# A change to a kernel

A Trainium2 kernel in raw Bass. Each change is traced through the code before it is run; then its result is given, and at the end why.

## The inputs

From the reference program:

~~~python
D_MODEL = 1024
BATCH = 1
SEQ = 512
DEPTH = 2
N_EVEN = (DEPTH + 1) // 2
N_ODD = DEPTH // 2
NORM_EPS = 1e-6
D_FF = 4 * D_MODEL
LRU_WIDTH = D_MODEL // 2
LRU_BLOCKS = 8
LRU_BLOCK = LRU_WIDTH // LRU_BLOCKS
CONV_WIDTH = 4
LRU_C = 8.0
RWKV_WIDTH = D_MODEL // 2
RWKV_HEAD = 64
RWKV_HEADS = RWKV_WIDTH // RWKV_HEAD
DECAY_LORA = 64
AAA_LORA = 64
GATE_LORA = 128
RWKV_LN_EPS = 64e-5
RWKV_COLS = 3 * RWKV_WIDTH + DECAY_LORA + AAA_LORA + GATE_LORA
AB_IN = 2 * LRU_WIDTH + RWKV_COLS
RET_HEADS = 4
RET_QK = D_MODEL
RET_V = 2 * D_MODEL
RET_DK = RET_QK // RET_HEADS
RET_DV = RET_V // RET_HEADS
RET_CHUNK = 128
RET_EPS = 1e-6
ROPE_BASE = 10000.0
RET_IN = 2 * RET_QK + 2 * RET_V
kernel_name = "hybrid_rglru_rwkv7_retention_trunk"
~~~

The reference program's inputs, by name, type and shape:

~~~text
x: float32 [1, 512, 1024]
norm_mix_pre: float32 [2, 1024]
norm_mix_post: float32 [2, 1024]
norm_ffn_pre: float32 [2, 1024]
norm_ffn_post: float32 [2, 1024]
ffn_w_in: float32 [2, 1024, 4096]
ffn_w_out: float32 [2, 4096, 1024]
ab_w_in: float32 [1, 1024, 2816]
ab_w_out: float32 [1, 1024, 1024]
lru_conv_w: float32 [1, 4, 512]
lru_conv_b: float32 [1, 512]
lru_wa: float32 [1, 8, 64, 64]
lru_ba: float32 [1, 512]
lru_wx: float32 [1, 8, 64, 64]
lru_bx: float32 [1, 512]
lru_lambda: float32 [1, 512]
rwkv_mu: float32 [1, 1792]
rwkv_w0: float32 [1, 512]
rwkv_w2: float32 [1, 64, 512]
rwkv_a0: float32 [1, 512]
rwkv_a2: float32 [1, 64, 512]
rwkv_g2: float32 [1, 128, 512]
rwkv_k_k: float32 [1, 512]
rwkv_k_a: float32 [1, 512]
rwkv_r_k: float32 [1, 512]
rwkv_ln_w: float32 [1, 512]
rwkv_ln_b: float32 [1, 512]
ret_w_in: float32 [1, 1024, 6144]
ret_w_out: float32 [1, 2048, 1024]
~~~

## The kernel

This version passes the check below. Parts that the changes do not touch are left out, as marked.

~~~python
from contextlib import ExitStack
import numpy as np
import concourse.bass as bass
from concourse import mybir
F32 = mybir.dt.float32
F32R = mybir.dt.float32r
ALU = mybir.AluOpType
ACT = mybir.ActivationFunctionType
P = 128
D = 1024
T = 512
KT = D // P
TT = T // P
FF = 4 * D
# ... lines 15 to 27 left out
def in_chunk(pair):
    return 4 * pair if pair else 1
def out_chunk(pair):
    return 7 + 4 * pair if pair + 1 < PAIRS else 16
AG_CHUNKS = [in_chunk(pair) + 2 for pair in range(PAIRS)]
# ... lines 33 to 106 left out
class Count:
# ... lines 108 to 112 left out
    def now(self, b):
        return self.n[b]
def trunk_kernel(nc, x, weights, pairs, vectors, const, ret_const, last_gain, out):
    with ExitStack() as ctx:
# ... lines 117 to 119 left out
        def S(name):
            name = SERIES_OF.get(name, (name,))[0]
            if name not in sems:
                sems[name] = ctx.enter_context(nc.semaphore(name))
            return sems[name]
# ... lines 125 to 132 left out
        fT = nc.alloc_sbuf_tensor_at("fT", [P, TT, D], F32, offset=f_at)
# ... lines 134 to 174 left out
        yH, yL = ([ab(f"{n}{i}", [2, T], F32R) for i in range(2)] for n in ("yH", "yL"))
# ... lines 176 to 186 left out
        S_low, gain_row = ffn("S_low", [4, 4, HALF], F32R), ffn("gain_row", D)
# ... lines 188 to 193 left out
        S_both = nc.alloc_sbuf_tensor_at("S_both", [P, 4, HALF], F32, offset=ffn.at - 4 * D)
        uT = nc.alloc_sbuf_tensor_at("uT", [P, TT, D], F32, offset=start)
# ... lines 196 to 249 left out
        def pv(q, pair):
            return pp[pair % 2][:, q:q + 1]
# ... lines 252 to 315 left out
        def chunk_ready(pe, c):
            pe.wait_ge(S("w_lo"), c + 1)
        def wtile(c, row, col, width):
            o = row * width + col
            return WH[c % RING][:, o:o + P], WL[c % RING][:, o:o + P]
        def columns(c, j, rows=KT, width=2 * P):
            return [wtile(c, k, j * P, width) for k in range(rows)]
        def units(pe, use, banks, ws, xs, left=0, tile_ready=None, part=None):
            for b in banks if part is None or part[0] == 0 else ():
                n = use.next(b)
                if n > 1:
                    pe.wait_ge(S(f"acc_free{b}"), n - 1)
            for k, (xh, xl) in enumerate(xs):
                if part is not None and not part[0] <= k < part[1]:
                    continue
                if tile_ready:
                    tile_ready(k)
                for b, w in zip(banks, ws):
                    wh, wl = w[k]
                    first = k == (part[0] if part else 0) and b == banks[0]
                    mm = pe.matmul(bank[b][:], wh, xh, start=(k == 0), stop=False)
                    if first and left > 0:
                        mm.then_inc(S("chunk_left"), 1)
                    mm = pe.matmul(bank[b][:], wh, xl, start=False, stop=False)
                    if first and left > 1:
                        mm.then_inc(S("chunk_left"), 1)
                    mm = pe.matmul(bank[b][:], wl, xh, start=False, stop=(k == len(xs) - 1))
                    if k == len(xs) - 1:
                        mm.then_inc(S(f"acc_full{b}"), 1)
# ... lines 345 to 395 left out
        def post_norm_pe(pe, use, m):
            chunk_ready(pe, NEXT[m])
# ... lines 398 to 411 left out
        def first_products(pe, use, m, banks, c):
            chunk_ready(pe, c + 1)
# ... lines 414 to 437 left out
        def x_tiles(pe, m):
            def tile_ready(kt):
                pe.wait_ge(S("x_hi"), x_count(m, kt))
                pe.wait_ge(S("x_lo"), x_count(m, kt))
            return tile_ready
# ... lines 443 to 445 left out
        def post_root_act(act, m):
            act.wait_ge(S("post_sums"), m + 1)
            if m == 1:
                nc.scalar.activation(post_root, bank[4][:, 0:TT], ACT.Sqrt, scale=1.0 / D).then_inc(S("post_root"), 1)
            else:
                nc.scalar.activation(post_root, bank[4][:, 0:TT], ACT.Sqrt, bias=epsc[:, 0:1],
                                     scale=1.0 / D).then_inc(S("post_root"), 1)
# ... lines 453 to 479 left out
        def mlp_floor_act(act, m, layer):
            act.wait_ge(S("pre_sums"), m + 1)
            act.wait_ge(S("eps"), 4)
            to = MLP_SCALE ** 2 * (EPS if layer else EPS * D) ** 0.5
            nc.scalar.activation(pre_root, bank[7][:, 0:TT], ACT.Square, bias=epsc[:, 3 + layer:4 + layer],
                                 scale=to / D).then_inc(S("pre_root"), 1)
        def pre_tiles_act(act, use, m, layer, kind, c):
# ... lines 487 to 491 left out
            for i, kt in enumerate(ORDER):
                h_is_ready(act, m - 1, i)
                if kt == 0:
                    act.wait_ge(S(f"acc_full{done}"), use.now(done))
# ... lines 496 to 500 left out
        def pre_root_act(act, m):
            act.wait_ge(S("pre_sums"), m + 1)
            nc.scalar.activation(pre_root, bank[4][:, 0:TT], ACT.Sqrt, bias=epsc[:, 0:1],
                                 scale=1.0 / D).then_inc(S("pre_root"), 1)
# ... lines 505 to 566 left out
        def combine(dve, use, m):
            for b in range(2):
                term = TERM_BANKS[m][b]
                dve.wait_ge(S(f"acc_free{term}"), use.now(term))
                dve.wait_ge(S(f"acc_full{b}"), use.now(b) + 1)
                nc.vector.tensor_tensor(bank[b][:], bank[b][:], terms[:, b, :], ALU.add).then_inc(S("combined"), 1)
        def add_to_f(dve, use, b, m, first):
            n = use.next(b)
            dve.wait_ge(S(f"acc_full{b}"), n)
            if first:
                nc.vector.tensor_copy(f[:, m, :], bank[b][:]).then_inc(S(f"acc_free{b}"), 1)
            else:
                nc.vector.tensor_tensor(f[:, m, :], f[:, m, :], bank[b][:], ALU.add).then_inc(S(f"acc_free{b}"), 1)
# ... lines 580 to 590 left out
        def out_by_token_pe(pe, use, c, done):
            for n, banks in enumerate(TOKEN_BANKS):
# ... lines 593 to 596 left out
                for half in range(2):
                    cj = c + 4 + 2 * n + half
                    chunk_ready(pe, cj)
# ... lines 600 to 613 left out
        def out_by_token_act(act, use, c, q):
            for n, banks in enumerate(TOKEN_BANKS):
                split_hi(act, c + 6 + 2 * n)
                for t, b in enumerate(banks):
                    u = use.next(b)
                    if q == QUARTERS - 1:
# ... lines 620 to 624 left out
                        if n:
                            act.wait_ge(S("token_sum"), t + 1)
                            act.wait_ge(S("pre_root"), PAIRS)
                            nc.scalar.activation(post_root[:, t:t + 1], squares[:, 2, t:t + 1], ACT.Sqrt,
                                                 bias=pre_root[:, t:t + 1], scale=1.0 / D).then_inc(S("token_root"), 1)
                    if t == 1:
                        split_hi(act, c + 7 + 2 * n)
        def out_by_token_dve(dve, use, c, q):
            def part(x, t, n):
                return x[:, t, n * T:(n + 1) * T]
            def stored(t, n, ks=((0, 4),)):
                dve.wait_ge(S("token_rstd"), t + 1)
                dve.wait_ge(S("token_term"), n * TT + t + 1)
                for k0, k1 in ks:
                    u, at = part(uT, t, n).rearrange("p (k c) -> p k c", c=P)[:, k0:k1, :], hT[t][:, 4 * n + k0:4 * n + k1, :]
                    nc.vector.scalar_tensor_tensor(at, u, post_rstd[:, t:t + 1], at, ALU.mult, ALU.add).then_inc(S("out_ready"), 1)
            for n, banks in enumerate(TOKEN_BANKS):
                split_lo(dve, c + 6 + 2 * n)
                for t, b in enumerate(banks):
                    u = use.next(b)
                    dve.wait_ge(S(f"acc_full{b}"), u)
                    if q == 0:
                        nc.vector.tensor_copy(part(fT, t, n), bank[b][:]).then_inc(S(f"acc_free{b}"), 1)
                    else:
                        nc.vector.tensor_tensor(part(fT, t, n), part(fT, t, n), bank[b][:],
                                                ALU.add).then_inc(S(f"acc_free{b}"), 1)
                    if q == QUARTERS - 1:
                        dve.wait_ge(S("gain_loaded"), 16)
                        dve.wait_ge(S(f"acc_free{b}"), u)
                        nc.vector.tensor_tensor(part(uT, t, n), part(fT, t, n), gain_row[:, n * T:(n + 1) * T],
# ... lines 655 to 683 left out
        def seven_pe(pe, use, c, q, done):
            for i, banks in enumerate(SEVEN_BANKS):
                ci = c + 4 + i
                chunk_ready(pe, ci)
# ... lines 688 to 706 left out
        def seven_by_feature_pe(pe, use, c, q, done):
            for i, banks in enumerate(SEVEN_BANKS):
                ci = c + 4 + i
                chunk_ready(pe, ci)
                for n, b in enumerate(banks):
# ... lines 712 to 714 left out
                    for o in range(2):
                        to, j = bank[b][:, o * HALF:(o + 1) * HALF], 2 * n + o
                        for k, (xh, xl) in enumerate(blocks_of(slice(0, HALF))[i]):
                            if j == 0:
                                block_ready(pe, i, k, q, done)
                            wh, wl = wtile(ci, k, j * P, T)
# ... lines 721 to 814 left out
        def ffn_pe(pe, use, c0, m, layer):
            for q in range(QUARTERS):
# ... lines 817 to 820 left out
                for j in range(0, 8 if layer or q < SEVEN else 16, 2):
# ... lines 822 to 827 left out
                    if q == 0 and j == 4:
                        pe.wait_ge(S("half_lo"), HALVES[m, 2])
                        units(pe, use, [ffn_bank(q, j)], [columns(cj, 0)], X, 2, part=(0, 4))
                        chunk_ready(pe, cj)
                        units(pe, use, [ffn_bank(q, j)], [columns(cj, 0)], X, 0, part=(4, KT))
                        units(pe, use, [ffn_bank(q, j + 1)], [columns(cj, 1)], X)
                        continue
                    chunk_ready(pe, cj)
                    for k in range(2):
                        units(pe, use, [ffn_bank(q, j + k)], [columns(cj, k)], X if j < 8 else A, 1 - k,
# ... lines 838 to 840 left out
                        if layer and q == 1 and j < 4 and k:
                            for t in (j, j + 1):
                                if t >= 2:
                                    pe.wait_ge(S("h_by_token"), 2 * t - 2)
                                else:
                                    for b in (4 + 2 * t, 5 + 2 * t):
                                        pe.wait_ge(S(f"acc_free{b}"), use.now(b))
# ... lines 848 to 907 left out
        def ffn_dve(dve, use, c0, m, layer):
            for q in range(QUARTERS):
# ... lines 910 to 916 left out
                for j in range(8 if layer or seven else 16):
# ... lines 918 to 947 left out
                    else:
                        for tokens in range(2):
                            after_added(dve, layer, tokens, (j - 8) // 4, (j - 8) % 4 // 2)
                        add_to_f(dve, use, b, j - 8, q == 0)
# ... lines 952 to 967 left out
        def in_bank(name, pair):
            if pair == 0 and name in ("k", "r"):
                return 2 if name == "k" else 7
            return 1 if name in ("r", "v") else 0
        def in_unit(pe, use, name, pair, part=(0, KT)):
            k, half = UNITS[name]
            c = in_chunk(pair) + k
            new = name in ("k", "ax", "ag")
            if new and part[0] == 0 and c != 1:
                chunk_ready(pe, c)
            units(pe, use, [in_bank(name, pair)], [columns(c, half, KT, P if name == "ag" else 2 * P)], X,
                  1 if new and part[0] == 0 and (name != "k" or pair == 0) else 0, part=part)
        def in_evac(dve, use, name, pair):
            b = in_bank(name, pair)
            n = use.next(b)
            dve.wait_ge(S(f"acc_full{b}"), n)
            if pair:
                dve.wait_ge(*nth({"r": "r_mixed", "k": "k_mixed", "v": "v_mixed", "ax": "lru_in",
                                  "ag": "ya_ready"}[name], pair))
# ... lines 987 to 1005 left out
                rows, cols = ROWS[j], slice((2 * i + par) * C, (2 * i + par + 1) * C)
                mm = pe.matmul(two_sums(pr, j, par, i), lhsT[rows, cols], rhs[rows, :, cols], start=True, stop=True)
            mm.then_inc(S(signal), 1)
        def two_turned(pe, pr, lhsT, rhs, signal):
            for i, par, j in CH:
                rows, cols = ROWS[j], square(par, i)
                mm = pe.matmul(two_sums(pr, j, par, i), lhsT[rows, cols], rhs[rows, :, cols], start=True, stop=True)
            mm.then_inc(S(signal), 1)
        def by_token(pe, b, vector, signal):
            for i in range(NCH // 2):
                mm = pe.transpose(bank[b][:, i * P:(i + 1) * P], vector[:, i * P:(i + 1) * P], eye)
            mm.then_inc(S(signal), 1)
        def centred_by_token(pe, b, vector, signal):
            for i in range(NCH // 2):
                mm = pe.matmul(bank[b][:, i * P:(i + 1) * P], vector[:, i * P:(i + 1) * P], centre, start=True, stop=True)
            mm.then_inc(S(signal), 1)
        def vectors_to_n(pe, b, lhsT, rhs, signal):
            for i, par, j in CH:
                rows, cols = ROWS[j], slice((2 * i + par) * C, (2 * i + par + 1) * C)
                mm = pe.matmul(bank[b][rows, square(par, i)], lhsT[rows, cols], rhs[rows, cols], start=True, stop=True)
            mm.then_inc(S(signal), 1)
        def turned(pe, pr, lhsT, rhs, signal):
            for i, par, j in CH:
                rows, cols = ROWS[j], square(par, i)
                mm = pe.matmul(bank[2 * pr + j][ROWS[par], i * C:(i + 1) * C], lhsT[rows, cols], rhs[rows, cols],
                               start=True, stop=True)
            mm.then_inc(S(signal), 1)
        def kept(pe, b, lhsT, rhs, signal):
            for i, par, j in CH:
                rows, cols = ROWS[j], square(par, i)
                mm = pe.matmul(bank[b][rows, cols], lhsT[rows, cols], rhs[rows, cols], start=True, stop=True)
            mm.then_inc(S(signal), 1)
        def of_twin(pr, w=0):
            return twin[pr][:].rearrange("p (b x) -> p b x", b=2)[:, :, w * T // 2:(w + 1) * T // 2]
        def halves(t):
            return t[:].rearrange("p (b x) -> p b x", b=2)
        def blocks_of_twin(pr, w=0):
            return twin[pr][:].rearrange("p (b x t) -> p b x t", b=2, t=C)[:, :, w * NCH // 2:(w + 1) * NCH // 2, :]
        def blocks(t):
            return t[:].rearrange("p (b i t) -> p b i t", b=2, t=C)
        def by_parity(t):
            return t[:].rearrange("p (i b t) -> p b i t", b=2, t=C)
        def table4(k):
            return cst[:, k:k + C][:, None, None, :].to_broadcast([P, 2, NCH // 2, C])
        def head_sums(pe, b, src, signal):
            for t in range(TT):
                mm = pe.matmul(bank[b][:, 2 * t:2 * t + 2], src[:, t * P:(t + 1) * P], head1,
                               start=(t == 0), stop=(t == TT - 1), skip_group_check=True)
            mm.then_inc(S(signal), 1)
        def head_spread(pe, b, src, signal):
            for t in range(TT):
                for j, rows in enumerate(ROWS):
                    mm = pe.matmul(bank[b][rows, t * P:(t + 1) * P],
                                   src[:, 2 * t + j:2 * t + j + 1].to_broadcast([P, C]), eye,
                                   start=True, stop=True)
# ... lines 1061 to 1067 stand in the diff
            return ready
        def out_units(pe, use, pair, ms=range(KT)):
            c = out_chunk(pair)
            if 0 in ms:
                chunk_ready(pe, c)
            y = pair % 2
            ws = [[wtile(c, k, m * P, D) for k in range(2)] for m in range(KT)]
            ys = [(yH[y][:, k, :], yL[y][:, k, :]) for k in range(2)]
            if pair == LAST:
                units(pe, use, [out_bank(m, pair) for m in range(4)], ws[:4], ys, 1, y_tile(pe, pair))
            for m in ms:
                if pair < LAST or m >= 4:
                    units(pe, use, [out_bank(m, pair)], [ws[m]], ys, 1 if m == 0 and pair < LAST - 1 else 0,
                          y_tile(pe, pair) if m == 0 else None)
        def front_pe(pe, use, p):
            def need(*names):
                for name in names:
                    pe.wait_ge(*nth(name, p + 1))
            def was(*names):
                for name in names:
                    pe.wait_ge(*nth(name, p))
            def low_ranks():
                w = pp[p % 2]
                pe.wait_ge(S(f"pp_loaded{p % 2}"), 16 * (p // 2) + 16)
                pe.matmul(bank[3][:], w[0:C, P_W2A2:P_W2A2 + P], lora[0:C, :], start=True, stop=True).then_inc(S("lin_w"), 1)
                pe.matmul(bank[4][:], w[C:P, P_W2A2:P_W2A2 + P], lora[C:P, :], start=True, stop=True).then_inc(S("lin_a"), 1)
            if p == PAIRS:
                out_units(pe, use, LAST - 1, (0, 1, 2))
                was("yc_sq", "ys")
                head_sums(pe, 6, ARK, "y_var")
# ... lines 1098 to 1104 stand in the diff
            if p == 0:
                pe.wait_ge(S("half_lo"), 2)
                in_unit(pe, use, "k", 0, (0, 4))
                chunk_ready(pe, 1)
                in_unit(pe, use, "k", 0, (4, KT))
                in_unit(pe, use, "r", 0, (0, 4))
                pe.wait_ge(S("lora_ready"), 1)
                low_ranks()
                in_unit(pe, use, "r", 0, (4, KT))
                need("kk_sq")
                head_sums(pe, 6, W[7], "kk_sum")
                in_unit(pe, use, "ax", 0, (0, 3))
                need("kk_inv")
                head_spread(pe, 5, kkinv, "kk_spread")
                in_unit(pe, use, "ax", 0, (3, KT))
            else:
                low_ranks()
                in_unit(pe, use, "k", p, (0, 3))
                was("yc_sq", "ys")
                head_sums(pe, 6, ARK, "y_var")
                in_unit(pe, use, "k", p, (3, KT))
                was("ln_inv")
                head_spread(pe, 7, lninv, "ln_spread")
            if p:
                in_unit(pe, use, "r", p, (0, 4))
                need("kk_sq")
                head_sums(pe, 6, W[7], "kk_sum")
                in_unit(pe, use, "r", p, (4, KT))
                need("kk_inv")
                head_spread(pe, 5, kkinv, "kk_spread")
                in_unit(pe, use, "ax", p)
            need("rk_ready")
            if p:
                was("yn")
            pe.matmul(bank[7][:], heads, W[3][:], start=True, stop=True).then_inc(S("rk_sum"), 1)
            pe.wait_ge(S("lora_ready"), 2)
            pe.matmul(bank[2][:], pp[p % 2][:, P_G2:P_G2 + P], gate_in[:], start=True, stop=True).then_inc(S("lin_g"), 1)
            in_unit(pe, use, "v", p)
            need("lru_in", "decay_rate", "iclr")
            pe.wait_ge(S("gate_blocks"), 4 * p + 4)
            pe.matmul(bank[3][:], BDa[:], lax[:], start=True, stop=True).then_inc(S("gate_r"), 1)
            pe.matmul(bank[4][:], BDx[:], lax[:], start=True, stop=True).then_inc(S("gate_i"), 1)
            in_unit(pe, use, "ag", p)
            if p in FILLED:
                out_units(pe, use, p - 1, range(4))
        def state_place(c):
            return bank[1 + c % 3][:, c // 3 * C:(c // 3 + 1) * C]
        def chunks_pe(pe, use, p):
            def need(*names):
# ... lines 1154 to 1159 stand in the diff
                          [(yH[y][:, i, :], yL[y][:, i, :]) for i in range(2)], part=(k, k + 1))
            need("z_ready", "b_ready", "kk_spread", "bonus")
            vectors_to_t(pe, 3, W[5], W[6], "azb", 0 if p in FILLED else 1)
            need("lru_i", "rd_ready")
            two_vectors_to_t(pe, 2, W[6], z_r, "azb_t")
            pe.wait_ge(S("acc_free1"), use.now(1))
            vectors_to_n(pe, 1, W[6], W[5], "azb_n")
            between(0)
            need("nn", "nt", "g_out", "lru_r")
            turned(pe, 1, W[0], W[1], "m2")
            need("o")
            turned(pe, 3, W[1], W[0], "m2_t")
            need("nt_n")
            by_token(pe, 1, W[5], "z_turned")
            between(1)
            need("m2_s", "m2_ts")
            turned(pe, 1, W[10], W[9], "m4")
            need("e1")
            two_turned(pe, 3, W[9], unit_squared, "e2")
            need("arb")
            two_vectors_to_t(pe, 2, W[7], z_r, "azk_t")
            need("m4_s", "m4_ts", "m4_i")
            turned(pe, 1, W[0], W[11], "m8")
            need("e2_s")
            turned(pe, 3, W[1], W[10], "e4")
            need("z_by_token")
            centred_by_token(pe, 1, W[2], "v_turned")
            between(2)
            need("m8_i", "e4_s")
            turned(pe, 1, W[9], W[5], "e8")
            need("azk", "v_by_token")
            kept(pe, 1, W[8], Vt, "x2")
            need("dt_s")
            turned(pe, 3, W[2], O, "po")
            turned(pe, 1, O, W[2], "po_t")
            need("x2_s", "ark")
            two_turned(pe, 2, W[2], z_x, "yz")
            by_token(pe, 1, W[7], "k_turned")
            between(3)
            need("po_s", "po_ts")
            kept(pe, 6, W[0], W[1], "po2")
            need("yz_s", "ipt")
            kept(pe, 7, W[4], W[10], "t1z")
            need("yx_s")
            kept(pe, 2, W[4], W[11], "t1x")
            need("k_by_token")
            by_token(pe, 1, W[6], "b_turned")
            between(4)
            need("t1z_s", "ip2")
            turned(pe, 2, W[8], W[0], "w1")
            need("t1x_s")
            turned(pe, 3, W[8], W[1], "w2")
            between(5)
            need("w1_s", "b_by_token")
            turned(pe, 1, W[7], Bt, "gg")
# ... lines 1215 to 1264 left out
        def front_act(act, use, p):
# ... lines 1266 to 1304 left out
            if p:
                was("yb_ready")
                nc.scalar.activation(yH[(p - 1) % 2][:, 1, :], Zt[:], ACT.Copy).then_inc(S("yb_hi"), 1)
# ... lines 1308 to 1324 left out
        FILLED = range(1, LAST)
        def ya_high(act, p):
            act.wait_ge(*nth("ya_ready", p + 1))
            nc.scalar.activation(yH[p % 2][:, 0, :], Bt[:], ACT.Copy).then_inc(S("ya_hi"), 1)
# ... lines 1329 to 1350 left out
            evac_bank("x2", X2, 1, "x2_s")
            evac("po", W[0], 3, "po_s")
            if p not in FILLED:
                ya_high(act, p)
            evac("yz", W[10], 2, "yz_s")
            nc.scalar.activation(halves(W[11]), of_twin(2, 1), ACT.Copy).then_inc(S("yx_s"), 1)
            need("ya_lo")
            evac_tokens("k_turned", Kt, 1, "k_by_token")
            evac_bank("t1z", W[0], 7, "t1z_s")
            evac_tokens("b_turned", Bt, 1, "b_by_token")
            evac("w1", W[7], 2, "w1_s")
            if p not in FILLED:
                split_hi(act, 4 * p + 4)
            split_hi(act, 4 * p + 5)
        MIXES = {"k": (Uk, W[1], 1), "r": (Ur, W[0], 0), "v": (Uv, W[2], 2)}
        def shift_mix(dve, p, name):
            U, dst, k = MIXES[name]
            mu = V_MIX + k * PAIRS + p
            nc.vector.tensor_tensor(mixdiff[:], U[:, 0:T], U[:, 1:T + 1], ALU.subtract).then_inc(S(name + "_diff"), 1)
            dve.wait_ge(S(name + "_diff"), p + 1)
            nc.vector.scalar_tensor_tensor(dst[:], mixdiff[:], vec[:, mu:mu + 1], U[:, 1:T + 1], ALU.mult,
                                           ALU.add).then_inc(S(name + "_mixed"), 1)
        def front_dve(dve, use, p):
            def need(*names):
                for name in names:
                    dve.wait_ge(*nth(name, p + 1))
            def was(*names):
                for name in names:
                    dve.wait_ge(*nth(name, p))
            def conv():
                nc.vector.tensor_scalar(lax[:], Uax[:, 0:T], pv(Q_CW, p), pv(Q_CB, p), ALU.mult, ALU.add).then_inc(S("conv"), 1)
                for k in range(1, 4):
                    dve.wait_ge(S("conv"), 3 * p + k)
                    nc.vector.scalar_tensor_tensor(lax[:], Uax[:, k:k + T], pv(Q_CW + k, p), lax[:], ALU.mult,
                                                   ALU.add).then_inc(S("lru_in" if k == 3 else "conv"), 1)
            def normalized():
                was("ln_spread", "ys")
                nc.vector.tensor_tensor(O[:], Zt[:], bank[7][:], ALU.mult).then_inc(S("yn"), 1)
                was("yn")
                nc.vector.tensor_scalar(O[:], O[:], pv(Q_LNW, p - 1), pv(Q_LNB, p - 1), ALU.mult,
                                        ALU.add).then_inc(S("y_affine"), 1)
                was("y_affine", "bonus")
                nc.vector.tensor_tensor(O[:], O[:], bonus[:], ALU.add).then_inc(S("y_bonus"), 1)
                was("y_bonus", "g_out")
                nc.vector.tensor_tensor(Zt[:], O[:], gout[:], ALU.mult).then_inc(S("yb_ready"), 1)
            def yb_low():
                was("yb_ready", "yb_hi")
                nc.vector.tensor_tensor(yL[(p - 1) % 2][:, 1, :], Zt[:], yH[(p - 1) % 2][:, 1, :],
                                        ALU.subtract).then_inc(S("yb_lo"), 1)
            def head_inverse():
                was("ln_root")
                nc.vector.reciprocal(lninv[:], lnroot[:]).then_inc(S("ln_inv"), 1)
            def adds(*ms):
                for m in ms:
# ... lines 1405 to 1411 stand in the diff
                    if m == 3:
                        of_old_low(dve, 1)
                        normalized()
                        yb_low()
                return
            if p == 0:
                in_evac(dve, use, "k", p)
                shift_mix(dve, p, "k")
            need("decay_rate")
            nc.vector.tensor_tensor_scan(W[5][:], cst[:, K_RESET:K_RESET + T], W[3][:], 0.0, ALU.mult,
                                         ALU.add).then_inc(S("cumlog"), 1)
            need("cumlog")
            nc.vector.tensor_tensor(W[6][:], W[5][:], W[3][:], ALU.subtract).then_inc(S("cumlog_before"), 1)
            need("iclr")
            nc.vector.tensor_scalar(X2[:], W[4][:], -1.0, pv(Q_KA, p), ALU.add, ALU.mult).then_inc(S("k_factor"), 1)
            if p:
                head_inverse()
                in_evac(dve, use, "k", p)
                shift_mix(dve, p, "k")
                normalized()
            if p == 0:
                split_lo(dve, 2)
            need("kk_sum")
            nc.vector.tensor_scalar(kkm[:], bank[6][:, 0:8], 1e-24, None, ALU.max).then_inc(S("kk_floor"), 1)
            need("k_factor", "k_mixed")
            nc.vector.scalar_tensor_tensor(X2[:], X2[:], 1.0, W[1][:], ALU.add, ALU.mult).then_inc(S("k_new"), 1)
            need("k_new", "dec_inv", "kk_sum")
            nc.vector.tensor_tensor(W[7][:], X2[:], W[9][:], ALU.mult).then_inc(S("kd_ready"), 1)
            need("kk_root")
            nc.vector.reciprocal(kkinv[:], kkroot[:]).then_inc(S("kk_inv"), 1)
            if p == 1:
                split_lo(dve, 4 * p + 1)
            if p:
                split_lo(dve, 4 * p + 2)
            in_evac(dve, use, "r", p)
            shift_mix(dve, p, "r")
            need("dec", "r_mixed")
            nc.vector.tensor_tensor(Rd[:], W[0][:], W[8][:], ALU.mult).then_inc(S("rd_ready"), 1)
            need("cumlog_before")
            nc.vector.scalar_tensor_tensor(W[3][:], W[0][:], pv(Q_RK, p), X2[:], ALU.mult,
                                           ALU.mult).then_inc(S("rk_ready"), 1)
            nc.vector.tensor_copy(PC[:], chunked(W[8])[:, :, C - 1]).then_inc(S("pc_ready"), 1)
            need("kk_spread")
            nc.vector.scalar_tensor_tensor(W[11][:], W[1][:], pv(Q_KK, p), bank[5][:], ALU.mult,
                                           ALU.mult).then_inc(S("kk_ready"), 1)
            need("kk_ready", "dec_before")
            nc.vector.scalar_tensor_tensor(W[5][:], W[11][:], -1.0, W[10][:], ALU.mult,
                                           ALU.mult).then_inc(S("z_ready"), 1)
            nc.vector.tensor_tensor(mixdiff[:], W[11][:], W[4][:], ALU.mult).then_inc(S("b_plain"), 1)
            need("b_plain")
            nc.vector.tensor_tensor(W[6][:], mixdiff[:], W[9][:], ALU.mult).then_inc(S("b_ready"), 1)
            if p:
                yb_low()
            dve.wait_ge(S("blocks_zero"), 2)
            if p:
                was("gate_i")
            for dst, k in ((BDa, P_WA), (BDx, P_WX)):
                for j, rows in enumerate(ROWS):
                    nc.vector.tensor_copy(dst[rows, j * C:(j + 1) * C],
                                          pp[p % 2][rows, k:k + C]).then_inc(S("gate_blocks"), 1)
            in_evac(dve, use, "ax", p)
            conv()
            split_lo(dve, 4 * p + 3)
            in_evac(dve, use, "v", p)
            need("b_ready")
            shift_mix(dve, p, "v")
            need("rk_sum", "v_mixed")
            nc.vector.tensor_tensor(bonus[:], W[2][:], bank[7][:], ALU.mult).then_inc(S("bonus"), 1)
            need("lru_i", "lru_in")
            nc.vector.tensor_tensor(Bt[:], Bt[:], lax[:], ALU.mult).then_inc(S("lru_iu"), 1)
            in_evac(dve, use, "ag", p)
            need("lru_a", "lru_root")
            nc.vector.scalar_tensor_tensor(Kt[:], ARB[:], 1.0, Kt[:], ALU.add, ALU.mult).then_inc(S("lru_scale"), 1)
            if p in FILLED:
                adds(0)
                lru_drive(dve, p)
                adds(1)
                lru_scan(dve, p)
                adds(2)
                ya_out(dve, p)
                adds(3)
                ya_low(dve, p)
        def lru_drive(dve, p):
            dve.wait_ge(*nth("lru_scale", p + 1))
            dve.wait_ge(*nth("lru_iu", p + 1))
            nc.vector.tensor_tensor(Kt[:], Kt[:], Bt[:], ALU.mult).then_inc(S("lru_drive"), 1)
        def lru_scan(dve, p):
            dve.wait_ge(*nth("lru_drive", p + 1))
            nc.vector.tensor_tensor_scan(Bt[:], ARB[:], Kt[:], 0.0, ALU.mult, ALU.add).then_inc(S("lru_h"), 1)
        def ya_out(dve, p):
            dve.wait_ge(*nth("lru_h", p + 1))
            dve.wait_ge(*nth("gelu", p + 1))
            nc.vector.tensor_tensor(Bt[:], Bt[:], Uag[:], ALU.mult).then_inc(S("ya_ready"), 1)
        def ya_low(dve, p):
            dve.wait_ge(*nth("ya_hi", p + 1))
            nc.vector.tensor_tensor(yL[p % 2][:, 0, :], Bt[:], yH[p % 2][:, 0, :], ALU.subtract).then_inc(S("ya_lo"), 1)
        def chunks_dve(dve, use, p):
            def need(*names):
                for name in names:
                    dve.wait_ge(*nth(name, p + 1))
            def masked(dst, pr, k, name, ready, w=0):
                need(name)
                nc.vector.tensor_tensor(blocks(dst), blocks_of_twin(pr, w), table4(k), ALU.mult).then_inc(S(ready), 1)
            def unit_added(dst, pr, name, ready):
                need(name)
                nc.vector.tensor_tensor(blocks(dst), blocks_of_twin(pr), table4(K_EYE2), ALU.add).then_inc(S(ready), 1)
            def copied(dst, pr, name, ready):
                need(name)
                nc.vector.tensor_copy(halves(dst), of_twin(pr)).then_inc(S(ready), 1)
# ... lines 1521 to 1526 stand in the diff
            need("azb_n")
            nc.vector.tensor_tensor(chunked(W[4]), chunked(bank[1]), table(K_D16T), ALU.mult).then_inc(S("nt_n"), 1)
            copied(W[10], 3, "m2_t", "m2_ts")
            need("lru_iu")
            masked(lax, 2, K_LE, "azb_t", "arb", 1)
            need("m4_s")
            unit_added(W[1], 1, "m4", "m4_i")
            need("m4_ts", "nt_i", "e2")
            nc.vector.tensor_tensor(blocks(W[10]), blocks_of_twin(3), blocks(W[3]), ALU.add).then_inc(S("e2_s"), 1)
            masked(W[8], 2, K_LT, "azk_t", "azk")
            add(4)
            unit_added(W[9], 1, "m8", "m8_i")
            masked(ARK, 2, K_LE, "azk_t", "ark", 1)
            if p in FILLED:
                split_lo(dve, 4 * p + 4)
            else:
                lru_drive(dve, p)
                lru_scan(dve, p)
                ya_out(dve, p)
            copied(W[1], 1, "po_t", "po_ts")
            unit_added(W[4], 1, "po_t", "ipt")
            add(5)
            if p not in FILLED:
                ya_low(dve, p)
            need("po2")
            nc.vector.tensor_tensor(chunked(W[8]), chunked(bank[6]), table(K_EYE2), ALU.add).then_inc(S("ip2"), 1)
            need("t1x")
            nc.vector.tensor_copy(W[1][:], bank[2][:]).then_inc(S("t1x_s"), 1)
            copied(W[9], 3, "w2", "w2_s")
            unit_added(W[11], 1, "gg", "g_s")
            need("pc_ready")
            for c in range(NCH - 1):
                if c == 1:
                    need("qq", "rd_ready")
                    nc.vector.tensor_tensor(blocks(W[10]), by_parity(Rd), blocks_of_twin(2), ALU.add).then_inc(S("q_s"), 1)
                dve.wait_ge(S("state_full"), (NCH - 1) * p + c + 1)
                nc.vector.tensor_scalar(W[3][:, c * C:(c + 1) * C], state_place(c),
                                        PC[:, c:c + 1], None, ALU.mult).then_inc(S("state"), 1)
                if c == 1:
                    add(6)
            add(7)
            if p not in FILLED:
                split_lo(dve, 4 * p + 4)
            if p:
                split_lo(dve, 4 * p + 5)
        def chunks_pool(pool, p):
            pool.wait_ge(*nth("nt", p + 1))
            nc.gpsimd.tensor_tensor(chunked(W[3]), chunked(W[0]), table(K_EYE2), ALU.add).then_inc(S("nt_i"), 1)
            pool.wait_ge(*nth("nt_n", p + 1))
            nc.gpsimd.tensor_tensor(chunked(W[4]), chunked(W[4]), table(K_EYE2), ALU.add).then_inc(S("e1"), 1)
            pool.wait_ge(S("state"), (NCH - 1) * (p + 1))
            for n in range(STEPS_BEFORE[p], STEPS_BEFORE[p + 1]):
                weight_sum_step(pool, n)
        def front_pool(pool, p):
            if p and p + 1 < PAIRS:
                pool.wait_ge(*nth("y_affine", p))
                pool.dma_start(pp[(p + 1) % 2][:], pairs[p + 1]).then_inc(S(f"pp_loaded{(p + 1) % 2}"), 16)
        def mixers_ab(eng, use, front, chunks):
            for p in range(PAIRS):
                front(eng, use, p)
                chunks(eng, use, p)
            front(eng, use, PAIRS)
        def last_out_pe(pe, use):
            post_norm_pe(pe, use, 0)
        def last_out_act(act, use):
            for m in range(KT):
                square_f(act, 0, m, use, out_bank(m, LAST))
                if m in (3, 4):
                    of_f_high(act, 1, m - 3)
                if m in (5, 7):
# ... lines 1597 to 1602 stand in the diff
                    post_sum_dve(dve, 0, m // 2 - 2 if m < 7 else 2)
                if m in (5, 7):
                    of_f_low(dve, 1, m // 7)
            one_half_lo(dve, FFN0_CHUNK + 1, 0, HALVES[0, 1])
        def ab_uses(use):
            for j in range(2):
                use.next(j)
            for p in range(PAIRS):
                for name in UNITS:
                    use.next(in_bank(name, p))
                for m in range(KT if p else 0):
                    use.next(out_bank(m, p - 1))
        def ret_out_banks(hd):
            return [2, 3, 4, 5, 0, 1, 6, 7] if hd == RET_LAST else [2, 3, 4, 5] * 2
        def ret_pe(pe, use, m):
            for hd in range(RET_HEADS):
                n4 = 4 * hd
                c = RET_AT[hd]
                qH, kH = qkH[hd % 2]
                qL, kL = qkL[hd % 2]
                cols = [columns(c, 0), columns(c, 1), columns(c + 1, 0), columns(c + 1, 1)]
                if hd == 0:
                    first_products(pe, use, m, [0, 1, 6, 7], c)
                    for b in (2, 3):
                        pe.wait_ge(S(f"acc_free{b}"), use.now(b))
                else:
                    chunk_ready(pe, c)
                    units(pe, use, [0, 1], cols[0:2], X, 1)
                    chunk_ready(pe, c + 1)
                    pe.wait_ge(S("y_ready"), n4)
                    units(pe, use, [6], cols[2:3], X, 1)
                    units(pe, use, [7], cols[3:4], X)
                    pe.wait_ge(S("y_gated"), n4)
                    for b in (2, 3, 4, 5):
                        pe.wait_ge(S(f"acc_free{b}"), use.now(b))
                for half in range(2):
                    cv = c + 2 + half
                    ahead = hd == 0 and half == 0
                    if ahead:
                        pe.wait_ge(S("half_lo"), HALVES[m, 2])
                        pieces = [(k, (0, 1)) for k in range(4)] + [(k, (t,)) for t in (2, 3) for k in range(4)]
                    else:
                        chunk_ready(pe, cv)
                        pieces = [(k, range(TT)) for k in range(4)]
                    for k, ts in pieces:
                        kt = half * 4 + k
                        wh, wl = (w[cv % RING][:, k * T:(k + 1) * T] for w in (WH, WL))
                        if ahead and (k, ts) == (2, (0, 1)):
                            pre_sums_pe(pe, m)
                            chunk_ready(pe, cv)
                        if ahead and (k, ts) == (3, (0, 1)):
                            pre_spread_pe(pe, m)
                        if ahead and (k, ts) == (0, (2,)):
                            pe.wait_ge(S("pre_root"), m + 1)
                        if ahead and (k, ts) == (0, (3,)):
# ... lines 1658 to 1668 left out
                def gate(E):
                    cg = c + 4 + E // 2
                    if E % 2 == 0:
                        chunk_ready(pe, cg)
                    units(pe, use, [E % 2], [columns(cg, E % 2)], X, 1 if E % 2 == 0 else 0)
# ... lines 1674 to 1710 left out
                if 0 < hd < RET_LAST:
                    for j in range(KT):
                        co = c + 6 + j // 4
                        if j % 4 == 0:
                            chunk_ready(pe, co)
                        if j < 4:
                            pe.wait_ge(S("y_gated"), n4 + j + 1)
                        units(pe, use, [banks[j]], [columns(co, j % 4, 4, T)], B[(hd - 1) % 2], 1 if j % 4 == 0 else 0,
                              b_tile(hd - 1) if j == 0 else None)
                if hd == RET_LAST:
                    for half in range(2):
# ... lines 1722 to 1725 left out
                        for own in range(2):
                            chunk_ready(pe, co + own)
                            for i, j in enumerate(js):
                                if half == 0 and own == 0:
                                    pe.wait_ge(S("y_gated"), n4 + j + 1)
                                units(pe, use, [banks[j]], [ws[i]], xs, 1 if i == 0 else 0,
# ... lines 1732 to 1798 left out
        def ret_dve(dve, use, m):
# ... lines 1800 to 1806 left out
            for hd in range(RET_HEADS):
# ... lines 1808 to 1890 left out
                for j in range(KT):
                    add_to_f(dve, use, banks[j], j, hd == 1)
# ... lines 1893 to 1936 left out
        def _(pool):
# ... lines 1938 to 1940 left out
            for layer in range(2):
                to = MLP_SCALE ** 2 * (EPS if layer else EPS * D) ** 0.5
# ... lines 1943 to 1974 left out
        def _(pe):
# ... lines 1976 to 1983 left out
            units(pe, use, [0, 1], first, X, 1, x_tiles(pe, 0), (0, 4))
            chunk_ready(pe, 0)
            units(pe, use, [0, 1], first, X, 0, x_tiles(pe, 0), (4, KT))
# ... lines 1987 to 2119 left out
def tile_rows(w, rows, cols):
    part = w[rows, cols]
    k = part.shape[0] // P
    return part.reshape(k, P, part.shape[1]).transpose(1, 0, 2).reshape(P, -1)
def weight_stream(a):
# ... lines 2125 to 2127 left out
    W2 = D // 2
# ... lines 2129 to 2144 left out
    def mlp(layer):
        w1, w2 = a["ffn_w_in"][layer], a["ffn_w_out"][layer]
        for q in range(QUARTERS):
            for j in range(4):
                chunks.append(tile_rows(w1, every, s(q * D + j * 2 * P, 2 * P)))
            for j in range(4):
                if layer or q < SEVEN:
                    chunks.append(tile_rows(w2, s(q * D + j % 2 * T, T), s(j // 2 * T, T)))
                else:
                    chunks.append(tile_rows(w2, s(q * D, D), s(j * 2 * P, 2 * P)))
# ... lines 2155 to 2158 left out
    for hd in range(RET_HEADS):
        chunks.append(tile_rows(r_in, every, s(hd * 2 * P, 2 * P)))
        chunks.append(tile_rows(r_in, every, s(D + hd * 2 * P, 2 * P)))
        for half in range(2):
            chunks.append(tile_rows(r_in, s(half * D // 2, D // 2), s(2 * D + hd * T, T)))
        for half in range(2):
            chunks.append(tile_rows(r_in, every, s(4 * D + hd * T + half * 2 * P, 2 * P)))
# ... lines 2166 to 2183 left out
def vector_table(a):
    norms = np.stack([a[k] for k in ("norm_mix_pre", "norm_mix_post", "norm_ffn_pre", "norm_ffn_post")], axis=1)
    norms = norms.reshape(2 * 4 * KT, P).T
    mu = a["rwkv_mu"][0][3 * D // 2:].reshape(2, P).T
    lam = a["lru_lambda"][0].reshape(PAIRS, P).T
    mix = a["rwkv_mu"][0][:3 * D // 2].reshape(3 * PAIRS, P).T
    return np.concatenate([norms, mu, lam, mix, lam[:, 0:1]], axis=1)
def kernel(**inputs):
# ... lines 2192 to 2195 left out
    arrays = {
# ... lines 2197 to 2202 left out
        "last_gain": np.ascontiguousarray(np.broadcast_to(a["norm_ffn_post"][1][None, :], (P, D))),
# ... lines 2204 to 2206 left out
    out = nc.dram_tensor("out_tm", (T, D), F32, kind="ExternalOutput").ap()
# ... lines 2208 to 2210 left out
~~~

## The check

Each version is built for the chip and then run in the instruction-level simulator with its race detector on. The run must end, and the outputs must be finite and agree with the reference within bounds. A version can fail by a data race, a semaphore race, a deadlock, NaN or inf, wrong values, a read of memory that it has not written, or a refusal by the build. The simulator fills memory that was never written with NaN and refuses most reads of bytes that still belong to an earlier tile.

## Change 1, to the kernel above

~~~diff
--- before.py
+++ after.py
@@ -1061,7 +1061,7 @@
             mm.then_inc(S(signal), 1)
         LAST = PAIRS - 1
         def out_bank(m, pair):
-            return (2, 5, 6, 7, 4, 1, 0, 3)[m] if pair == LAST else (1, 0, 3, 4)[m % 4] if pair == LAST - 1 else (m + 1) % 2 if m < 4 else 0
+            return (2, 5, 6, 7, 4, 1, 0, 3)[m] if pair == LAST else (1, 0, 3, 4, 1, 0, 0, 0)[m] if pair == LAST - 1 else (m + 1) % 2 if m < 4 else 0
         def y_tile(pe, pair):
             def ready(k):
                 pe.wait_ge(S("yb_lo" if k else "ya_lo"), pair + 1)
@@ -1098,7 +1098,6 @@
                 out_units(pe, use, LAST - 1, (3, 4))
                 was("ln_inv")
                 head_spread(pe, 7, lninv, "ln_spread")
-                out_units(pe, use, LAST - 1, (5, 6, 7))
                 was("yn")
                 out_units(pe, use, LAST)
                 return
@@ -1154,6 +1153,13 @@
                 for name in names:
                     pe.wait_ge(*nth(name, p + 1))
             def between(n):
+                if p == LAST and n < 6:
+                    y, m, k = (p - 1) % 2, 5 + n // 2, n % 2
+                    if n == 0:
+                        chunk_ready(pe, out_chunk(p - 1))
+                    units(pe, use, [out_bank(m, p - 1)], [[wtile(out_chunk(p - 1), i, m * P, D) for i in range(2)]],
+                          [(yH[y][:, i, :], yL[y][:, i, :]) for i in range(2)],
+                          tile_ready=y_tile(pe, p - 1) if m == 5 else None, part=(k, k + 1))
                 if p in FILLED:
                     y, m, k = (p - 1) % 2, 4 + n // 2, n % 2
                     units(pe, use, [out_bank(m, p - 1)], [[wtile(out_chunk(p - 1), i, m * P, D) for i in range(2)]],
@@ -1405,7 +1411,7 @@
                     add_to_f(dve, use, out_bank(m, p - 1), m, p == 1)
             if p == PAIRS:
                 last = [out_bank(m, LAST - 1) for m in range(KT)]
-                for m in range(KT):
+                for m in range(5):
                     add_to_f(dve, use, last[m], m, False)
                     if m == 2:
                         head_inverse()
@@ -1521,6 +1527,8 @@
             def add(m):
                 if p in FILLED:
                     add_to_f(dve, use, out_bank(m, p - 1), m, p == 1)
+                if p == LAST and m < 7:
+                    add_to_f(dve, use, out_bank(m + 1, p - 1), m + 1, False)
             masked(W[1], 3, K_D16, "azb", "nn")
             masked(W[0], 2, K_D16T, "azb_t", "nt")
             masked(O, 3, K_O, "azb", "o")
@@ -1597,6 +1605,7 @@
                     one_half_hi(act, FFN0_CHUNK + 1, m // 7)
             post_root_act(act, 0)
         def last_out_dve(dve, use):
+            dve.wait_ge(S("acc_free1"), use.now(1))
             for m in range(KT):
                 add_to_f(dve, use, out_bank(m, LAST), m, False)
                 if m in (4, 6, 7):
~~~

### Trace

1. The hunks in order.
   - `out_bank(m, LAST - 1)` becomes 1,0,3,4,1,0,0,0 (m=6 moves from bank 3 to 0, m=7 from bank 4 to 0).
   - `front_pe(PAIRS)` loses `out_units(..., (5, 6, 7))`.
   - `between(n)` gains an arm for p == LAST: m = 5..7, one k-half per call, with `chunk_ready` at n=0.
   - `front_dve(PAIRS)` adds only m = 0..4.
   - `add(m)` in `chunks_dve` adds m+1 for m < 7 at p == LAST.
   - `last_out_dve` opens with a wait on `acc_free1`.

2. Indices. LRU_WIDTH 512 over 128 agrees with PAIRS = 4, hence LAST = 3, FILLED = 1,2 and `out_chunk(2)` = 15. `between(0..5)` gives (m,k) = (5,0),(5,1),(6,0),(6,1),(7,0),(7,1). All six calls are printed, `between(5)` standing before `gg`. Each m gets both halves once. `add(4)`, `add(5)`, `add(6)` become adds of 5, 6, 7, and `add(7)` is excluded by `m < 7`. Together with `range(5)` all eight features are added once.

3. Does the split unit keep its group? With `part=(0,1)`, `use.next(0)` runs and `start=(k == 0)` opens the group. With `part=(1,2)` no new use is taken, and `stop` and `acc_full0` come at k = len(xs)-1 = 1. Could another matmul in bank 0 clear its written bits in between? The printed chunk products target `turned` pr 1 and 3 (banks 2,3,6,7), `two_turned`/`two_vectors_to_t` on twins 2 and 3, and banks 1, 2, 3, 6, 7. `state_place` uses 1 to 3. Bank 0 is not among them, so the group stays whole. The Trainium skill's PSUM page limits a clear to the written bank and its quadrants, so products in other banks cannot harm it.

4. Use counts on bank 0. After `ag` of pair 3 let the count be N. PE order: m=5 → N+1, m=6 → N+2, m=7 → N+3, then m=1 in `front_pe(PAIRS)` → N+4. DVE order: `add` of 5, 6, 7, then m=1 in the last front. The orders agree. Bank 1: m=0 then m=4 on both engines. Banks 3 and 4: m=2 and m=3 once each. `ab_uses` sums through `out_bank` itself, so ACT's counts also become four, two, one, one for pair 2. The squares of `last_out_act` thus wait on the right values.

5. Are the operands ready at `between(0)`? `chunk_ready(pe, 15)` waits for `w_lo` at 16. `front_dve` at p=3 runs `split_lo(dve, 4 * p + 3)` = 15 before `chunks_dve`. `y_tile(pe, 2)` waits for `ya_lo` 3 (from `ya_low` in the front of p=2) at k=0, and `yb_lo` 3 (from `yb_low` in the front of p=3) at k=1. Both precede the chunks on DVE. m=6 and m=7 lack the callback, but follow m=5 on PE. The buffer is yH[0]/yL[0]; pair 3 writes index 1. Closed.

6. Can chunk 15 be overwritten or released early? The release at `azb` for p=3 comes before chunk 15 is read, and marks the preceding chunk; the release for 15 is the left=1 of `out_units(LAST)`, still after all pair-2 units. `left` is 0 in the new calls and was 0 in the removed ones for pair 2, so the total of `chunk_left` stays. The ring length is left out, but the release of 15 moves only relative to work that has left before it.

7. Deadlock in p=3? PE at m=5 waits for `acc_free0` of `ag`, given in `front_dve`. DVE at `add(4)` waits for the end of `between(1)`; PE needs before that `nn`, `nt`, `o`, `nt_n` from DVE, all issued earlier, plus ACT evacuations. PE at `between(2)` waits for m=5's add, which stands after `azk` on DVE and needs no later PE work. DVE at `add(5)` waits for `between(3)`; PE before it needs `m8_i`, `azk`, `ark`, all issued earlier on DVE, and `x2_s`, `yz`'s inputs from elsewhere.

8. The unfilled path differs: ACT's `ya_high` waits for `ya_ready`, and later `need("ya_lo")`. `ya_out` precedes `add(5)`; `ya_low` follows it. So does `between(3)` depend on something ACT does after `need("ya_lo")`? The evacuations after it are `k_by_token`, `t1z_s`, `b_by_token`, `w1_s`. PE asks for `k_by_token` only after `between(3)`. No cycle. `between(4)` waits for the m=6 add; `between(5)` completes m=7 before `gg`, while `add(6)` comes at c == 1 of the states. Closed too.

9. The removed block carried waits on the frees of m=1, m=2 and m=3 (banks 0, 3, 4). What now orders the `f` adds of LAST after those of pair 2? DVE issues adds 0 to 3 and then `normalized`, whose `was("yn")` wait is met by an instruction later than those adds. The DVE queue is in order (the Trainium skill, PSUM page: VectorE queues are strict FIFO), and the Vector page says a held or waited later op is what makes same-engine data safe. PE also waits for `yn` before LAST, so its overwrites of banks 5, 6, 7 and 2 still come after those adds. Later LAST units on banks 4, 1, 0, 3 wait on `acc_free` of m=3, 4, 1, 2.

10. The add of m=4 follows `yb_low`, and no `yn`-type wait covers it. Before, PE waited on nothing of bank 1 before LAST m=5 either, but more adds stood between. Now LAST m=4 on bank 4 reads f[:,4,:]. The new `dve.wait_ge(S("acc_free1"), use.now(1))` names the last bank-1 use, which is exactly m=4's add; its increment is already issued on DVE, so the wait can end. The next `acc_free1` increment is LAST m=5, issued by DVE after the wait, so the wait has a single meaning.

11. f[:,5..7] for pair 2: the pair-1 adds happened in the chunks of p=2 on bank 0, and PE took bank 0 for pair 3 only after their frees. The new adds wait on later `acc_full0`, so the read-modify-write is ordered. Bank 7 for `ln_spread` and bank 6 for `y_var` are untouched by the move.

12. Weighing. Counts, operands, release totals and the wait graph agree. The sharing of names in `SERIES_OF` is left out, but no named signal changes its order on its engine. The riskiest new access is the LAST add to f[:,4,:] after the shortened tail; the added `acc_free1` wait closes it. The forecast is a pass.

Verdict before the run: it passes the check (chance of passing: 86 in 100).

### Result

The version passed the check.

## Why change 1 passed

A near version failed with a data race:

~~~text
RaceCondition: Single-core race (core 0)
READ(f) without proper synchronization with prior op WRITE(f) which is DVE instruction #375, but this READ is only synchronized with DVE instructions through #374.
Prior Instruction I-12025 : DVE TensorTensor wait:S[acc_full1]>=14 out=[dt.float32@f_set+2048:[[4096, 128], [1, 512]]] in=[dt.float32@f_set+2048:[[4096, 128], [1, 512]], dt.float32@bank0_set+512:[[1024, 128], [1, 512]]] op=AluOpType.add  update:S[acc_free1]++1
[cut]
~~~

From that version to this one:

~~~diff
--- before.py
+++ after.py
@@ -1606,4 +1606,5 @@
             post_root_act(act, 0)
         def last_out_dve(dve, use):
+            dve.wait_ge(S("acc_free1"), use.now(1))
             for m in range(KT):
                 add_to_f(dve, use, out_bank(m, LAST), m, False)
~~~

The weak place is `f[:, 4, :]`. The last front adds m = 4 of pair 2 from bank 1, after `yb_low()`. `last_out_dve` reads that slice again once `acc_full4` comes.

In the old kernel, PE's LAST unit m = 4 uses bank 4 and waited on `acc_free4` from the pair-2 add of m = 7. DVE issued that add after the add of m = 4. The change puts m = 7 in bank 0, so the last `acc_free4` now comes from m = 3, and `for m in range(5)` makes m = 4 the final add. PE's `y_tile` wait on `yb_lo` reaches only the instruction before it.

The near version's message agrees. The unsynchronised write is at `f_set+2048`, which is 4 × 512, from `bank0_set+512` (bank 1), and synchronisation ends at #374, one short of #375. #374 is likely the `yb_low` subtract; the reader, whose line is cut, is likely the LAST add of m = 4.

The added `dve.wait_ge(S("acc_free1"), use.now(1))` waits for that write's own increment: `use.now(1)` is 14, the message's `acc_full1` value. The deciding rule comes from the message, and the Trainium skill's VectorE page agrees that DVE program order alone does not make a read-after-write safe.

On a chip. No chip run of this version is shown, and a pass in the simulator leaves that open.

The trace in hindsight. The forecast was right. Step 10 decided it, by tying the `acc_free1` wait to the add of m = 4. Its "more adds stood between" was not the old protection: that was `acc_free4` from m = 7.
Step 3 is false in "`turned` pr 1 and 3 (banks 2,3,6,7)": `turned(pe, 2, ...)` also writes banks 4 and 5. Bank 0 still stays free.
Step 9 is false in "a held or waited later op is what makes same-engine data safe": the measured remedies are the semaphore, one intervening DVE op or strict ordering.
Step 6 rested on the unprinted ring length and `vectors_to_t` body. The pass settles that doubt and the wait graph of steps 7 and 8 for the simulator only.

To carry over. When output tiles are given other PSUM banks or the tail of an accumulation loop is shortened, find for each slice of the SBUF accumulator which bank-free wait ordered its last write before the next read, and check that this wait still names an instruction at or after that write.
